# Low half of the weight split: ScalarE writes the negated high half and a GpSimd-queue accumulating DMA adds the staged weights, with `w_lo_ready` rescaled

A Trainium2 kernel in raw Bass, reviewed for correctness before it was run.

## The reference

~~~python
import math
import jax, jax.numpy as jnp
from jax import lax
import numpy as np
D_MODEL = 1024
BATCH = 1
SEQ = 512
DEPTH = 2
HEAD_DIM = 64
N_A_LAYERS = DEPTH // 2
N_B_LAYERS = DEPTH - N_A_LAYERS
FOX_HEADS = D_MODEL // HEAD_DIM
SWA_Q_HEADS = D_MODEL // HEAD_DIM
SWA_KV_HEADS = SWA_Q_HEADS // 8
SWA_GROUP = SWA_Q_HEADS // SWA_KV_HEADS
WINDOW = 128
Q_BLOCK = 128
D_FF = 4 * D_MODEL
N_BUCKETS = 32
REL_MAX_DIST = 128
NORM_EPS = 1e-6
kernel_name = "yoco_fox_swa_sink_hybrid"
def _rmsnorm(x, g):
    xf = x.astype(jnp.float32)
    y = xf * lax.rsqrt(jnp.mean(xf * xf, axis=-1, keepdims=True) + NORM_EPS)
    return (y * g.astype(jnp.float32)).astype(x.dtype)
def _t5_causal_bucket(dist):
    n = np.maximum(dist, 0)
    max_exact = N_BUCKETS // 2
    large = max_exact + (np.log(np.maximum(n, 1) / max_exact)
                         / np.log(REL_MAX_DIST / max_exact)
                         * (N_BUCKETS - max_exact)).astype(np.int32)
    large = np.minimum(large, N_BUCKETS - 1)
    return np.where(n < max_exact, n, large).astype(np.int32)
def _sq_relu_mlp(h, w_up, w_down):
    u = h @ w_up
    return (jnp.square(jax.nn.relu(u))) @ w_down
def _fox_attention(h, w_in, b_f, g_q, g_k, w_out):
    bsz, seq, _ = h.shape
    hw = FOX_HEADS * HEAD_DIM
    proj = h @ w_in
    q = _rmsnorm(proj[..., :hw].reshape(bsz, seq, FOX_HEADS, HEAD_DIM), g_q)
    k = _rmsnorm(proj[..., hw:2 * hw].reshape(bsz, seq, FOX_HEADS, HEAD_DIM), g_k)
    v = proj[..., 2 * hw:3 * hw].reshape(bsz, seq, FOX_HEADS, HEAD_DIM)
    log_f = jax.nn.log_sigmoid(proj[..., 3 * hw:].astype(jnp.float32)
                               + b_f.astype(jnp.float32))
    c = jnp.cumsum(log_f, axis=1).transpose(0, 2, 1)
    scale = HEAD_DIM ** -0.5
    outs = []
    for blk in range(seq // Q_BLOCK):
        t0, t1 = blk * Q_BLOCK, (blk + 1) * Q_BLOCK
        s = jnp.einsum('bqhd,bkhd->bhqk', q[:, t0:t1], k[:, :t1]).astype(jnp.float32) * scale
        s = s + c[:, :, t0:t1, None] - c[:, :, None, :t1]
        mask = np.arange(t1)[None, :] <= np.arange(t0, t1)[:, None]
        s = jnp.where(mask, s, -jnp.inf)
        p = jax.nn.softmax(s, axis=-1).astype(v.dtype)
        outs.append(jnp.einsum('bhqk,bkhd->bqhd', p, v[:, :t1]))
    o = jnp.concatenate(outs, axis=1).reshape(bsz, seq, hw)
    return o @ w_out
def _shared_kv(h, g_kv, w_kv, g_k):
    bsz, seq, _ = h.shape
    kvw = SWA_KV_HEADS * HEAD_DIM
    kv = _rmsnorm(h, g_kv) @ w_kv
    k = _rmsnorm(kv[..., :kvw].reshape(bsz, seq, SWA_KV_HEADS, HEAD_DIM), g_k)
    v = kv[..., kvw:].reshape(bsz, seq, SWA_KV_HEADS, HEAD_DIM)
    return k, v
def _band(x):
    bsz, seq = x.shape[:2]
    xb = x.reshape(bsz, seq // WINDOW, WINDOW, *x.shape[2:])
    prev = jnp.pad(xb[:, :-1], ((0, 0), (1, 0), (0, 0), (0, 0), (0, 0)))
    return jnp.concatenate([prev, xb], axis=2)
def _swa_sink_attention(h, w_q, g_q, k_band, v_band, sinks, rel_bias, w_out):
    bsz, seq, _ = h.shape
    nblk = seq // WINDOW
    q = _rmsnorm((h @ w_q).reshape(bsz, seq, SWA_Q_HEADS, HEAD_DIM), g_q)
    qb = q.reshape(bsz, nblk, WINDOW, SWA_KV_HEADS, SWA_GROUP, HEAD_DIM)
    s = jnp.einsum('bnqkgd,bnjkd->bnkgqj', qb, k_band).astype(jnp.float32) * (HEAD_DIM ** -0.5)
    dist = np.arange(WINDOW)[:, None] + WINDOW - np.arange(2 * WINDOW)[None, :]
    bias = rel_bias.astype(jnp.float32)[_t5_causal_bucket(dist)]
    bias = bias.transpose(2, 0, 1).reshape(SWA_KV_HEADS, SWA_GROUP, WINDOW, 2 * WINDOW)
    s = s + bias[None, None]
    valid = (dist >= 0) & (dist < WINDOW)
    blk_ok = (np.arange(nblk)[:, None] > 0) | (np.arange(2 * WINDOW)[None, :] >= WINDOW)
    mask = valid[None, :, :] & blk_ok[:, None, :]
    s = jnp.where(mask[None, :, None, None], s, -jnp.inf)
    sink = jnp.broadcast_to(
        sinks.astype(jnp.float32).reshape(1, 1, SWA_KV_HEADS, SWA_GROUP, 1, 1),
        s.shape[:-1] + (1,))
    p = jax.nn.softmax(jnp.concatenate([s, sink], axis=-1), axis=-1)[..., :-1]
    o = jnp.einsum('bnkgqj,bnjkd->bnqkgd', p.astype(v_band.dtype), v_band)
    return o.reshape(bsz, seq, SWA_Q_HEADS * HEAD_DIM) @ w_out
def setup_inputs(seed: int = 0) -> dict:
    key = jax.random.key(seed)
    ks = jax.random.split(key, 20)
    f32 = jnp.float32
    hw = FOX_HEADS * HEAD_DIM
    qw = SWA_Q_HEADS * HEAD_DIM
    kvw = SWA_KV_HEADS * HEAD_DIM
    def nrm(k, shape, fan_in):
        return jax.random.normal(k, shape, f32) * (fan_in ** -0.5)
    def gain(k, shape):
        return 1.0 + 0.05 * jax.random.normal(k, shape, f32)
    return {
        "x": jax.random.normal(ks[0], (BATCH, SEQ, D_MODEL), f32),
        "g_attn": gain(ks[1], (DEPTH, D_MODEL)),
        "g_mlp": gain(ks[2], (DEPTH, D_MODEL)),
        "w_in_a": nrm(ks[3], (N_A_LAYERS, D_MODEL, 3 * hw + FOX_HEADS), D_MODEL),
        "b_f": 3.0 + 0.5 * jax.random.normal(ks[4], (N_A_LAYERS, FOX_HEADS), f32),
        "gq_a": gain(ks[5], (N_A_LAYERS, HEAD_DIM)),
        "gk_a": gain(ks[6], (N_A_LAYERS, HEAD_DIM)),
        "w_out_a": nrm(ks[7], (N_A_LAYERS, hw, D_MODEL), hw),
        "g_kv": gain(ks[8], (D_MODEL,)),
        "w_kv": nrm(ks[9], (D_MODEL, 2 * kvw), D_MODEL),
        "gk_b": gain(ks[10], (HEAD_DIM,)),
        "w_q_b": nrm(ks[11], (N_B_LAYERS, D_MODEL, qw), D_MODEL),
        "gq_b": gain(ks[12], (N_B_LAYERS, HEAD_DIM)),
        "sinks": 0.5 * jax.random.normal(ks[13], (N_B_LAYERS, SWA_Q_HEADS), f32),
        "rel_bias": 0.2 * jax.random.normal(ks[14], (N_BUCKETS, SWA_Q_HEADS), f32),
        "w_out_b": nrm(ks[15], (N_B_LAYERS, qw, D_MODEL), qw),
        "w_up": nrm(ks[16], (DEPTH, D_MODEL, D_FF), D_MODEL),
        "w_down": nrm(ks[17], (DEPTH, D_FF, D_MODEL), D_FF),
    }
def reference(x, g_attn, g_mlp, w_in_a, b_f, gq_a, gk_a, w_out_a, g_kv, w_kv, gk_b,
              w_q_b, gq_b, sinks, rel_bias, w_out_b, w_up, w_down):
    h = x
    k_band = None
    v_band = None
    for layer in range(DEPTH):
        if layer < N_A_LAYERS:
            a = layer
            h = h + _fox_attention(_rmsnorm(h, g_attn[layer]), w_in_a[a], b_f[a],
                                   gq_a[a], gk_a[a], w_out_a[a])
        else:
            b = layer - N_A_LAYERS
            if b == 0:
                k_sh, v_sh = _shared_kv(h, g_kv, w_kv, gk_b)
                k_band, v_band = _band(k_sh), _band(v_sh)
            h = h + _swa_sink_attention(_rmsnorm(h, g_attn[layer]), w_q_b[b], gq_b[b],
                                        k_band, v_band, sinks[b], rel_bias, w_out_b[b])
        h = h + _sq_relu_mlp(_rmsnorm(h, g_mlp[layer]), w_up[layer], w_down[layer])
    return h
_drawn_inputs = setup_inputs
def setup_inputs(seed=0):
    import zlib
    import numpy as np
    out = dict(_drawn_inputs(seed))
    spreads = {}
    factors = {'gq_a': 3.57,
     'gk_a': 3.5,
     'g_kv': 5.081,
     'gk_b': 8.0,
     'gq_b': 8.0,
     'sinks': 64.0,
     'rel_bias': 3.375}
    for name, (base, spread) in spreads.items():
        noise = np.random.default_rng([zlib.crc32(name.encode()), seed]).standard_normal(out[name].shape)
        drawn = base * np.exp(spread * noise) if base else spread * noise
        out[name] = __import__('jax').numpy.asarray(drawn.astype(out[name].dtype))
    for name, factor in factors.items():
        out[name] = (out[name] * factor).astype(out[name].dtype)
    return out
~~~

## The kernel before

This version passed the check below.

Parts that the change does not touch are left out, as marked.

~~~python
from contextlib import ExitStack
import numpy as np
import concourse.bass as bass
from concourse import mybir
ALU = mybir.AluOpType
ACT = mybir.ActivationFunctionType
F32 = mybir.dt.float32
F32R = mybir.dt.float32r
AX_X = mybir.AxisListType.X
P = 128
D = 1024
T = 512
HD = 64
HEADS = 16
PAIRS = HEADS // 2
F = 4 * D
KC = D // P
TB = T // P
FH = F // 2 // P
WINDOW = 128
N_BUCKETS = 32
REL_MAX_DIST = 128
EPS = 1e-6
NEG = -1e30
UNIT = 2048
U_V = 0
U_PAIR = 4
U_OUT = [12, 53]
U_UP = [16, 32, 57, 73]
U_DOWN = [24, 40, 65, 81]
U_KV = 48
U_Q = 49
N_UNITS = 89
FILL_V, FILL_ATTN0, FILL_OUT_A, FILL_MLP0, FILL_KV, FILL_Q, FILL_OUT_B, FILL_MLP1 = range(8)
GAIN = {FILL_V: 0, FILL_ATTN0: 0, FILL_Q: 1, FILL_MLP0: 2, FILL_MLP1: 3, FILL_KV: 4}
C_IDENT, C_BLK, C_OND = 0, 128, 256
C_TEMP = 384
C_ANTI, C_ONES, C_MASKA, C_MASKT, C_HOT, C_NEG = 384, 512, 640, 768, 896, 1280
C_ALL = 1664
# ... lines 40 to 60 left out
def build(nc, x, g_attn, g_mlp, w_in_a, b_f, gq_a, gk_a, w_out_a, g_kv, w_kv, gk_b,
          w_q_b, gq_b, sinks, rel_bias, w_out_b, w_up, w_down, consts, out):
    with ExitStack() as ctx:
        base = nc.sbuf_base
        room = (nc.sbuf_bytes_remaining // 32) * 32
        ctx.enter_context(nc.sbuf_tensor("arena", [P, room // 4 - 8], F32))
# ... lines 67 to 75 left out
        def sem(name):
            return ctx.enter_context(nc.semaphore(name))
# ... lines 78 to 105 left out
        KB = 1024
# ... lines 107 to 152 left out
        ps = ctx.enter_context(nc.psum_tensor("ps", [P, 8, T], F32))
        ext = nc.dram_tensor("ext", [HEADS, 384], F32, kind="Internal").ap()
# ... lines 155 to 247 left out
        r_lo_ready = sem("r_lo_ready")
        fin_ready = sem("fin_ready")
        fin_turned = sem("fin_turned")
        out_copied = sem("out_copied")
        out_stored = [sem("out_stored0"), sem("out_stored1")]
        def after(eng, s, count):
            if not (isinstance(count, int) and count <= 0):
                eng.wait_ge(s, count)
        SCORE_BANKS = ((2, 3, 4), (5, 6, 7))
        V_BANKS = (0, 2, 4, 0)
        Q_BANKS = (0, 4, 0, 0, 0, 0, 0, 0)
        block = ctx.enter_context(nc.Block())
        @block.sync
        def _(sp):
            def slot_free(u):
                after(sp, w_lo_ready, u - 1)
            def load(u, s, src, **shape):
                slot_free(u)
                dst = stage[:, s, :].rearrange("p (k n) -> p k n", **shape)
                sp.dma_start(dst, src).then_inc(landed[s], 16)
            sp.dma_start(kept[:], consts[:, 0:C_TEMP]).then_inc(consts_landed, 16)
            w_in = w_in_a[0].rearrange("(k p) n -> p k n", p=P)
            for v in range(4):
                if v == 2:
                    sp.dma_start(ctemp[:], consts[:, C_TEMP:C_ALL]).then_inc(ctemp_landed, 16)
                load(U_V + v, (U_V + v) % 2, w_in[:, :, 2 * D + 256 * v:2 * D + 256 * v + 256], k=KC)
                if v == 0:
                    for b in range(TB):
                        sp.dma_start(x_in[:, b, :], x[0, b * P:(b + 1) * P, :]).then_inc(x_landed[b], 16)
                if v == 1:
                    sp.dma_start(rel[0:N_BUCKETS, :], rel_bias).then_inc(small_landed, 16)
                    sp.dma_start(sinkb[:], sinks[0].partition_broadcast(P)).then_inc(small_landed, 16)
                    sp.dma_start(g_in2[0:16, :], g_mlp.rearrange("l (k p) -> (l k) p", p=P)).then_inc(small_landed, 16)
                    sp.dma_start(g_in2[16:24, :], g_kv.rearrange("(k p) -> k p", p=P)).then_inc(small_landed, 16)
                    for n, g in enumerate((gq_a[0], gk_a[0], gq_b[0], gk_b)):
                        sp.dma_start(g_in2[24 + n:25 + n, :].rearrange("o (t d) -> o t d", t=2),
                                     g[None, None, :].to_broadcast([1, 2, HD])).then_inc(small_landed, 16)
                    sp.wait_ge(wf_zero, 2)
                    sp.dma_start(bf[0:HEADS, :], b_f[0].rearrange("(h o) -> h o", o=1)).then_inc(wf_landed, 16)
                    sp.dma_start(wf[:, :, 0:HEADS], w_in[:, :, 3 * D:3 * D + HEADS]).then_inc(wf_landed, 16)
            def load_pair(i, s):
                slot_free(U_PAIR + i)
                dst = stage[:, s, :].rearrange("p (t k n) -> p t k n", t=2, k=KC)
                for t in range(2):
                    sp.dma_start(dst[:, t], w_in[:, :, bass.ds(i * P + t * D, P)]).then_inc(landed[s], 16)
            with sp.Fori(0, PAIRS // 2) as i:
                for j in range(2):
                    load_pair(2 * i + j, (U_PAIR + j) % 2)
            def load_out(which, w):
                src = w.rearrange("(k p) n -> p k n", p=P)
# ... lines 298 to 301 left out
            def load_mlp(d):
                layer, half = d // 2, d % 2
                up = w_up[layer].rearrange("(k p) n -> p k n", p=P)
                with sp.Fori(0, 4) as i:
                    for j in range(2):
                        u = U_UP[d] + j
                        load(u + 2 * i, u % 2, up[:, :, bass.ds(i * 512 + 256 * j + half * (F // 2), 256)], k=KC)
                down = w_down[layer, half * (F // 2):(half + 1) * (F // 2), :].rearrange("(k p) n -> p k n", p=P)
                with sp.Fori(0, 4) as i:
                    for j in range(2):
                        u = U_DOWN[d] + j
                        load(u + 2 * i, u % 2, down[:, :, bass.ds(i * 256 + 128 * j, P)], k=FH)
            load_out(0, w_out_a[0])
            load_mlp(0)
            sp.wait_ge(xn_ready, KC * (FILL_OUT_A + 1))
            sp.wait_ge(bias_row_stored, 16)
            hank_src = bass.AP(ext.tensor, 0, [[1, P], [384, HEADS], [1, 2 * WINDOW]])
            sp.dma_start(hank[:], hank_src).then_inc(hank_landed, 16)
            load_mlp(1)
            load(U_KV, U_KV % 2, w_kv.rearrange("(k p) n -> p k n", p=P), k=KC)
            wq = w_q_b[0].rearrange("(k p) n -> p k n", p=P)
            for v in range(4):
                load(U_Q + v, (U_Q + v) % 2, wq[:, :, 256 * v:256 * v + 256], k=KC)
            load_out(1, w_out_b[0])
            load_mlp(2)
            load_mlp(3)
            dst = out[0].rearrange("(b p) n -> p b n", p=P)
            for n in range(KC):
                sp.wait_ge(out_copied, n + 1)
                sp.dma_start(dst[:, :, n * P:(n + 1) * P], out_sb[:, n % 2]).then_inc(out_stored[n % 2], 16)
            for s in range(2):
                sp.wait_ge(out_stored[s], 16 * KC // 2)
        @block.gpsimd
        def _(pool):
            nc.gpsimd.memset(wf[:], 0.0).then_inc(wf_zero, 1)
            def low(u, s):
                pool.wait_ge(w_hi_ready, u + 1)
                for q in range(4):
                    c = slice(q * UNIT // 4, (q + 1) * UNIT // 4)
                    ins = nc.gpsimd.tensor_tensor(w_lo[:, s, c], stage[:, s, c], w_hi[:, s, c].bitcast(F32),
                                                  ALU.subtract)
                ins.then_inc(w_lo_ready, 1)
            def low_squares(lo, hi, t, ready, count, split):
                pool.wait_ge(ready, count)
                nc.gpsimd.tensor_tensor(lo[:], sqt[:, t, :], hi[:].bitcast(F32), ALU.subtract).then_inc(split, 1)
            def fox_squares(i, t):
                low_squares(fox_sq_lo, fox_sq_hi, t, fox_squared, 2 * i + t + 1, fox_squares_split)
            with pool.Fori(0, U_PAIR // 2 + 1) as i:
                low(2 * i, 0)
                low(2 * i + 1, 1)
            def fox_step(i, s):
                fox_squares(i, 0)
                low(U_PAIR + i + 1, s)
                fox_squares(i, 1)
            fox_step(1, 0)
            with pool.Fori(1, PAIRS // 2) as t:
                fox_step(2 * t, 1)
                fox_step(2 * t + 1, 0)
            low(U_PAIR + PAIRS + 1, 1)
            with pool.Fori((U_PAIR + PAIRS + 2) // 2, (U_Q + 1) // 2) as i:
                low(2 * i, 0)
                low(2 * i + 1, 1)
            low(U_Q + 1, (U_Q + 1) % 2)
            pool.wait_ge(hankel_hi_ready, 1)
            for half in range(2):
                heads = slice(half * HEADS // 2, (half + 1) * HEADS // 2)
                nc.gpsimd.tensor_tensor(hk_lo[:, heads, :], hank[:, heads, :], hk_hi[:, heads, :].bitcast(F32),
                                        ALU.subtract).then_inc(hankel_lo_ready, 1)
                if half == 0:
                    low(U_Q + 2, (U_Q + 2) % 2)
            for j in range(PAIRS - 2):
                low_squares(swa_sq_lo, swa_sq_hi, 0, swa_squared, j + 4, swa_squares_split)
                if j % 2 == 1:
                    u = U_Q + 3 + j // 2
                    low(u, u % 2)
            u = U_Q + PAIRS // 2 + 2
            low(u, u % 2)
            assert (u + 1) % 2 == 0
            with pool.Fori((u + 1) // 2, N_UNITS // 2) as i:
                low(2 * i, 0)
                low(2 * i + 1, 1)
            low(N_UNITS - 1, 0)
        @block.scalar
        def _(act):
            def split(count, u, s):
                act.wait_ge(landed[s], 16 * count)
                after(act, w_used, u - 1)
                nc.scalar.activation(w_hi[:, s, :], stage[:, s, :], ACT.Copy).then_inc(w_hi_ready, 1)
            act.preload_act_table_set("natural_log_exp_and_others")
            act.dma_start(g_in[:], g_attn.rearrange("l (k p) -> (l k) p", p=P)).then_inc(gain_landed, 16)
            def norm_square(q, h_base, c, slot):
                act.wait_ge(h_written, h_base + c + 1)
                after(act, norm_accumulated, 9 * q + c if not (q == 0 and isinstance(c, int) and c < 2) else 0)
                src = hT[:, bass.ds(c, 1), :].rearrange("p a n -> p (a n)")
                nc.scalar.activation(sqt[:, slot, :], src, ACT.Square).then_inc(norm_squared, 1)
            def norm_rstd(q):
                act.wait_ge(norm_summed, q + 1)
                nc.scalar.activation(rst[:, 0, :], ps[:, 7, :], ACT.Ln, bias=EPS).then_inc(norm_ln_step, 1)
                act.wait_ge(norm_ln_step, 2 * q + 1)
                nc.scalar.activation(rst[:, 0, :], rst[:, 0, :], ACT.Exp, scale=-0.5).then_inc(norm_ln_step, 1)
                act.wait_ge(norm_ln_step, 2 * q + 2)
                nc.scalar.activation(sqt[:, 0, :], rst[:, 0, :], ACT.Square).then_inc(norm_rstd_ready, 1)
            def fill_hi():
                for c in range(KC):
# ... lines 406 to 410 left out
                    nc.scalar.activation(xn_hi[:, c, :], x_hat[:, c, :], ACT.Identity,
                                         scale=gains[:, c:c + 1]).then_inc(xn_hi_ready, 1)
            def h_hi(fill, h_base, c):
                act.wait_ge(h_written, h_base + c + 1)
                src = hT[:, bass.ds(c, 1), :].rearrange("p a n -> p (a n)")
                dst = xn_hi[:, bass.ds(c, 1), :].rearrange("p a n -> p (a n)")
                nc.scalar.activation(dst, src, ACT.Identity,
                                     scale=gains[:, bass.ds(8 * GAIN[fill] + c, 1)]).then_inc(xn_hi_ready, 1)
            split(1, 0, 0)
            act.wait_ge(constants_ready, 1)
            for c in range(KC):
                h_hi(FILL_V, 0, c)
                if 2 <= c < 6:
                    if c == 2:
                        act.wait_ge(landed[1], 16)
                    quarter = slice((c - 2) * UNIT // 4, (c - 1) * UNIT // 4)
                    ins = nc.scalar.activation(w_hi[:, 1, quarter], stage[:, 1, quarter], ACT.Copy)
                    if c == 5:
                        ins.then_inc(w_hi_ready, 1)
            for c in range(KC):
                norm_square(0, 0, c, c % 2)
                if c == 3:
                    split(2, 2, 0)
            norm_rstd(0)
            split(2, 3, 1)
            act.wait_ge(bias_row_ready, 1)
            act.dma_start(ext, ext_sb[:]).then_inc(bias_row_stored, 16)
            split(2 + 2, 4, 0)
            fill_hi()
            split(2 + 2, 5, 1)
            act.wait_ge(gate_projected, 1)
            act.wait_ge(bias_row_stored, 16)
# ... lines 443 to 445 left out
            act.wait_ge(gate_scalar_step, 2)
            nc.scalar.activation(ct[:, 1, :], ct[:, 1, :], ACT.Exp, scale=-1.0).then_inc(gate_scalar_step, 1)
            act.wait_ge(gate_scalar_step, 3)
            nc.scalar.activation(ct[:, 1, :], ct[:, 1, :], ACT.Ln, bias=1.0).then_inc(gate_scalar_step, 1)
            def fox_square(i, t):
                if t == 0:
                    act.wait_ge(fox_q_projected, i + 1)
                else:
                    act.wait_ge(w_used, U_PAIR + i + 1)
                after(act, fox_normed, 2 * i - 1 + t)
                nc.scalar.activation(raw[:, t, :], ps[:, t, :], ACT.Copy)
                ins = nc.scalar.activation(sqt[:, t, :], ps[:, t, :], ACT.Square)
                if not (isinstance(i, int) and i == 0):
# ... lines 459 to 461 left out
            def fox_rstd(i, t):
                act.wait_ge(fox_summed, 2 * i + t + 1)
                nc.scalar.activation(rst[:, t, :], ps[:, t, :], ACT.Ln, bias=EPS).then_inc(fox_ln_step, 1)
                act.wait_ge(fox_ln_step, 4 * i + 2 * t + 1)
                nc.scalar.activation(rst[:, t, :], rst[:, t, :], ACT.Exp, scale=-0.5).then_inc(fox_ln_step, 1)
                act.wait_ge(fox_ln_step, 4 * i + 2 * t + 2)
                nc.scalar.activation(sqt[:, t, :], rst[:, t, :], ACT.Square).then_inc(fox_rstd_ready, 1)
            def fox_hi(i):
                act.wait_ge(fox_normed, 2 * i + 2)
                for e in range(2):
                    after(act, fox_scores_done, 2 * i - 1 + e)
                    own = slice(64 * e, 64 * e + 64)
                    nc.scalar.activation(qk_hi[own, :, e, :], qkn[own], ACT.Copy).then_inc(fox_hi_ready, 1)
            def fox_cross(i):
                for e in range(2):
                    own, other = slice(64 * e, 64 * e + 64), slice(64 - 64 * e, 128 - 64 * e)
                    nc.scalar.activation(qk_x[own, 0, e, :], qkn[own, 0, :], ACT.Copy)
                    nc.scalar.activation(qk_x[other, 1, e, :], qkn[own, 1, :], ACT.Copy).then_inc(fox_cross_ready, 1)
            def fox_exp(j, e):
                act.wait_ge(fox_scores_done, 2 * j + e + 1)
# ... lines 482 to 490 left out
            def reciprocal(dst, den, done, n):
                nc.scalar.activation(dst, den, ACT.Ln).then_inc(done, 1)
                act.wait_ge(done, 2 * n + 1)
                nc.scalar.activation(dst, dst, ACT.Exp, scale=-1.0).then_inc(done, 1)
            def fox_den(j):
                for e in range(2):
# ... lines 497 to 519 left out
            def out_hi(which, ready, c):
                act.wait_ge(ready, 2 * c + 2)
                nc.scalar.activation(o_hi[which][:, c, :], o_t[:, c, :], ACT.Copy).then_inc(xn_hi_ready, 1)
            fox_step(1, 2 + 4, 0)
            with act.Fori(1, 3) as t:
# ... lines 525 to 529 left out
            SLOT = 5
# ... lines 531 to 572 left out
            def query_hi(c):
                if c < KC - 1:
                    act.wait_ge(kv_chunk_used, c + 1)
                else:
                    act.wait_ge(w_used, U_KV + 1)
                h_hi(FILL_Q, 24, c)
            for c in range(2):
# ... lines 580 to 590 left out
            def swa_rstd(m):
# ... lines 592 to 594 left out
                act.wait_ge(swa_ln_step, 2 * m + 1)
                nc.scalar.activation(q_rst[:], q_rst[:], ACT.Exp, scale=-0.5).then_inc(swa_ln_step, 1)
                act.wait_ge(swa_ln_step, 2 * m + 2)
                nc.scalar.activation(sqt[:, 0, :], q_rst[:], ACT.Square).then_inc(swa_rstd_ready, 1)
# ... lines 599 to 632 left out
            act.wait_ge(hank_landed, 16)
            nc.scalar.activation(hk_hi[:], hank[:], ACT.Copy).then_inc(hankel_hi_ready, 1)
            swa_square(1, q_raw[:, 0, :])
            act.wait_ge(swa_normed, 1)
# ... lines 637 to 667 left out
            for n in range(KC):
# ... lines 669 to 671 left out
                if n >= 1:
# ... lines 673 to 675 left out
                    nc.scalar.activation(out_sb[:, turn_out % 2], ps[:, 6 + turn_out % 2, :].rearrange(
                        "p (b n) -> p b n", b=TB), ACT.Copy).then_inc(out_copied, 1)
            act.wait_ge(fin_turned, KC)
            act.wait_ge(out_stored[1], 16 * (KC // 2 - 1))
            nc.scalar.activation(out_sb[:, 1], ps[:, 7, :].rearrange("p (b n) -> p b n", b=TB),
                                 ACT.Copy).then_inc(out_copied, 1)
        @block.vector
        def _(dve):
            V = nc.vector
# ... lines 685 to 687 left out
            def norm_add(q, c, slot):
                dve.wait_ge(norm_squared, KC * q + c + 1)
                dve.wait_ge(norm_accumulated, 9 * q + c + 1)
                V.tensor_tensor(acc, acc, sqt[:, slot, :], ALU.add).then_inc(norm_accumulated, 1)
            def newton(square, mean_square, y, refined, count):
                V.scalar_tensor_tensor(out=square, in0=mean_square, scalar=EPS, in1=square, op0=ALU.add,
# ... lines 694 to 707 left out
            def h_lo(fill, c):
                dve.wait_ge(xn_hi_ready, KC * fill + c + 1)
                one = [t[:, bass.ds(c, 1), :].rearrange("p a n -> p (a n)") for t in (hT, xn_hi, xn_lo)]
                V.scalar_tensor_tensor(out=one[2], in0=one[0], scalar=gains[:, bass.ds(8 * GAIN[fill] + c, 1)],
                                       in1=one[1].bitcast(F32), op0=ALU.mult, op1=ALU.subtract).then_inc(xn_ready, 1)
            def out_lo(which, fill, c):
                dve.wait_ge(xn_hi_ready, KC * fill + c + 1)
                V.tensor_tensor(o_lo[which][:, c, :], o_t[:, c, :], o_hi[which][:, c, :].bitcast(F32),
                                ALU.subtract).then_inc(xn_ready, 1)
            for c in range(KC):
                dve.wait_ge(x_turned, c + 1)
# ... lines 719 to 725 left out
            V.tensor_tensor(ext_sb[:], ps[0:HEADS, 6, 0:384], ctemp[0:HEADS, C_NEG - C_TEMP:C_NEG - C_TEMP + 384],
                            ALU.add).then_inc(bias_row_ready, 1)
            norm_refine(0)
            for c in range(KC):
# ... lines 730 to 738 left out
            dve.wait_ge(wf_split, 1)
            V.tensor_tensor(wf_lo[:], wf[:], wf_hi[:].bitcast(F32), ALU.subtract).then_inc(wf_split, 1)
            dve.wait_ge(ctemp_landed, 16)
            for dst, src in ((ident_r, ident), (blk_r, blk), (anti_r, C_ANTI), (ones_r, C_ONES), (maskA_r, C_MASKA), (maskT_r, C_MASKT)):
# ... lines 743 to 774 left out
            V.scalar_tensor_tensor(out=ct[:, 1, :], in0=ct[:, 0, :], scalar=0.0, in1=ct[:, 1, :],
                                   op0=ALU.min, op1=ALU.subtract).then_inc(gate_vector_step, 1)
            dve.wait_ge(gate_vector_step, 2)
            V.tensor_tensor_scan(out=ct[:, 2, :], data0=ct[:, 3, :], data1=ct[:, 1, :], initial=0.0,
                                 op0=ALU.mult, op1=ALU.subtract).then_inc(gate_vector_step, 1)
            dve.wait_ge(gate_vector_step, 3)
            V.tensor_copy(c_split[0:32, :], ct[0:32, 2, :]).then_inc(gate_vector_step, 1)
            dve.wait_ge(gate_vector_step, 4)
            V.tensor_tensor(c_split[32:64, :], ct[0:32, 2, :], c_split[0:32, :].bitcast(F32),
                            ALU.subtract).then_inc(gate_vector_step, 1)
            dve.wait_ge(gate_vector_step, 5)
            def fox_c(i):
# ... lines 787 to 802 left out
            def fox_lo(i):
                for e in range(2):
# ... lines 805 to 807 left out
                    V.tensor_tensor(qk_x[own, 1, e, :], qkn[own, 1, :], qk_hi[own, 1, e, :].bitcast(F32),
                                    ALU.subtract).then_inc(fox_lo_ready, 1)
            def fox_max(j):
                for e in range(2):
# ... lines 812 to 822 left out
            def reciprocal(y, den, refined, n):
                V.scalar_tensor_tensor(out=den, in0=den, scalar=-1.0, in1=y, op0=ALU.mult, op1=ALU.mult
                                       ).then_inc(refined, 1)
                dve.wait_ge(refined, 2 * n + 1)
                V.scalar_tensor_tensor(out=y, in0=den, scalar=2.0, in1=y, op0=ALU.add, op1=ALU.mult).then_inc(refined, 1)
                dve.wait_ge(refined, 2 * n + 2)
            def fox_out(j):
# ... lines 830 to 862 left out
            def add_chunk(bank, c):
                dst = hT[:, bass.ds(c, 1), :].rearrange("p a n -> p (a n)")
                V.tensor_tensor(dst, dst, ps[:, bank, :], ALU.add).then_inc(h_written, 1)
            def add_out(which, q, fill):
                acc_zero()
# ... lines 868 to 876 left out
            def mlp_up(d):
                scale = rst[:, 0:1, :].to_broadcast([P, 2, T])
                with dve.Fori(0, 4) as t:
                    for j in range(2):
# ... lines 881 to 889 left out
                        V.tensor_tensor(r_lo[:, bass.ds(2 * i, 2), :], sqt[:],
                                        r_hi[:, bass.ds(2 * i, 2), :].bitcast(F32), ALU.subtract).then_inc(r_lo_ready, 1)
                        dve.wait_ge(r_lo_ready, 8 * d + i + 1)
            def mlp_down(d, q=None, fill=None):
# ... lines 894 to 925 left out
            def swa_lo(i):
# ... lines 927 to 931 left out
                ins.then_inc(swa_lo_ready, 1)
            dve.wait_ge(w_used, U_KV + 1)
            swa_raw(0, 1, qkn[:, 1, :])
            for c in range(5, KC):
# ... lines 936 to 972 left out
            def swa_den(j):
                for e in range(2):
                    dve.wait_ge(swa_out_done, 2 * j + e + 1)
                    dve.wait_ge(swa_sinks_ready, 2 * j + e + 1)
                    own, other = slice(64 * e, 64 * e + 64), slice(64 - 64 * e, 128 - 64 * e)
                    V.tensor_tensor(qkn[own, 1, :], ps[other, 6 + e, :], psink[e][other, :], ALU.add).then_inc(swa_den_ready, 1)
            def swa_out(j):
                dve.wait_ge(swa_recip_step, 2 * j + 2)
# ... lines 981 to 1007 left out
            for n in range(KC):
                dve.wait_ge(w_used, U_DOWN[3] + n + 1)
                after(dve, fin_turned, n - 1)
                V.tensor_tensor(qkn[:, n % 2, :], hT[:, n, :], ps[:, 4 + n % 2, :], ALU.add).then_inc(fin_ready, 1)
        @block.tensor
        def _(pe):
# ... lines 1014 to 1021 left out
            for b in range(TB):
                pe.wait_ge(x_landed[b], 16)
                for c in range(KC):
                    if b == 0 and c == KC - 1:
                        pe.wait_ge(constants_ready, 1)
                    ins = nc.tensor.transpose(ps[:, c, b * P:(b + 1) * P], x_in[:, b, c * P:(c + 1) * P], ident)
                    if b == TB - 1:
                        ins.then_inc(x_turned, 1)
            def norm_sum(q):
                pe.wait_ge(norm_accumulated, 9 * q + 9)
                mm(ps[:, 7, :], ones_d, acc, start=True, stop=True).then_inc(norm_summed, 1)
            pe.wait_ge(h_written, 2)
            for v in range(4):
                u = U_V + v
                s = u % 2
                pe.wait_ge(w_lo_ready, u + 1)
                if v == 3:
                    pe.wait_ge(v_stored, 1)
                wh = w_hi[:, s, :].rearrange("p (k n) -> p k n", k=KC)
                wl = w_lo[:, s, :].rearrange("p (k n) -> p k n", k=KC)
                for k in range(KC):
                    if v == 0:
                        pe.wait_ge(xn_ready, k + 1)
                    if (v, k) == (1, 5):
                        pe.wait_ge(ctemp_landed, 16)
                        pe.wait_ge(small_landed, 16 * 8)
                        mm(ps[0:HEADS, 6, 0:384], rel[0:N_BUCKETS, :],
                           ctemp[0:N_BUCKETS, C_HOT - C_TEMP:C_HOT - C_TEMP + 384], start=True, stop=True).then_inc(bias_row_made, 1)
                    if (v, k) == (1, 6):
                        norm_sum(0)
                    if (v, k) == (2, 3):
# ... lines 1053 to 1058 left out
                    for b in range(TB):
                        o = ps[:, V_BANKS[v] + b // 2, 256 * (b % 2):256 * (b % 2) + 256]
                        xs = slice(b * P, (b + 1) * P)
                        ins = three(o, xn_hi[:, k, xs], xn_lo[:, k, xs], wh[:, k, :], wl[:, k, :],
                                    k == 0 and b % 2 == 0, k == KC - 1 and b % 2 == 1)
                    if v == 3 and k < KC - 1:
                        ins.then_inc(v_chunk_used, 1)
                ins.then_inc(w_used, 1)
            pe.wait_ge(wf_split, 2)
            pe.wait_ge(constants_ready, 3)
            for k in range(KC):
                pe.wait_ge(xn_ready, KC * FILL_ATTN0 + k + 1)
                ins = three(ps[:, 6, :], wf_hi[:, k, :], wf_lo[:, k, :], xn_hi[:, k, :], xn_lo[:, k, :],
                            k == 0, k == KC - 1)
            ins.then_inc(gate_projected, 1)
            pe.wait_ge(v_stored, 4)
            def proj_pair(i, s, t, sum_before=None):
                if t == 0:
                    pe.wait_ge(w_lo_ready, U_PAIR + i + 1)
                after(pe, fox_rstd_refined, 4 * i - 3 + 2 * t)
                wh = w_hi[:, s, :].rearrange("p (t k n) -> p t k n", t=2, k=KC)
                wl = w_lo[:, s, :].rearrange("p (t k n) -> p t k n", t=2, k=KC)
                for k in range(KC):
                    if k == 2 and sum_before is not None:
                        fox_sum(*sum_before)
                    ins = three(ps[:, t, :], wh[:, t, k], wl[:, t, k], xn_hi[:, k, :], xn_lo[:, k, :], k == 0, k == KC - 1)
                ins.then_inc(w_used if t else fox_q_projected, 1)
            def fox_sum(i, t):
                if isinstance(i, int) and i == 0:
                    pe.wait_ge(fox_squared, t + 1)
                    mm(ps[:, t, :], blk, sqt[:, t, :], start=True, stop=True).then_inc(fox_summed, 1)
                else:
                    pe.wait_ge(fox_squares_split, 2 * i + t - 1)
                    mm(ps[:, t, :], blk_r[:], fox_sq_hi[:], start=True, stop=False)
# ... lines 1093 to 1113 left out
            def fox_scores(j):
                pe.wait_ge(fox_lo_ready, 2 * j + 2)
                pe.wait_ge(fox_cross_ready, 2 * j + 2)
                for e in range(2):
                    pe.wait_ge(fox_diag_ready, 2 * j + e + 1)
                    b0, b1, b2 = SCORE_BANKS[e]
                    for kb, bank, c0, start in ((0, b0, 0, True), (3, b1, 0, True), (1, b1, P, False), (2, b2, 0, True)):
                        n = (TB - kb) * P
                        o = ps[:, bank, c0:c0 + n]
                        ks, qs = slice(kb * P, (kb + 1) * P), slice(kb * P, T)
                        mm(o, qk_hi[:, 1, e, ks], qk_hi[:, 0, e, qs], start=start, stop=False)
                        mm(o, qk_x[:, 1, e, ks], qk_x[:, 0, e, qs], start=False, stop=False)
# ... lines 1126 to 1141 left out
            pe.wait_ge(ones_ready, 2)
            proj_pair(0, 0, 0)
            proj_pair(0, 0, 1, (0, 0))
            def fox_step(i, s):
                proj_pair(i, s, 0, (0, 1) if isinstance(i, int) and i == 1 else None)
                fox_max_scores(i - 1)
                proj_pair(i, s, 1, (i, 0))
                fox_scores(i - 1)
                fox_sum(i, 1)
                fox_pv(i - 1)
            fox_step(1, 1)
            with pe.Fori(1, 4) as t:
                fox_step(2 * t, 0)
                fox_step(2 * t + 1, 1)
            def unit_d(u, s, banks, fill=None, k_waits=False, m=(xn_hi, xn_lo)):
                pe.wait_ge(w_lo_ready, u + 1)
                wh = w_hi[:, s, :].rearrange("p (k n) -> p k n", k=KC)
                wl = w_lo[:, s, :].rearrange("p (k n) -> p k n", k=KC)
                for k in range(KC):
                    if k_waits:
                        pe.wait_ge(xn_ready, KC * fill + k + 1)
                    for n in range(2):
                        ins = three(ps[:, banks + n, :], wh[:, k, n * P:(n + 1) * P], wl[:, k, n * P:(n + 1) * P],
                                    m[0][:, k, :], m[1][:, k, :], k == 0, k == KC - 1)
                ins.then_inc(w_used, 1)
            def out_piece(which, j, halves, steps):
                u = U_OUT[which] + j
                fill = [FILL_OUT_A, FILL_OUT_B][which]
                wh = w_hi[:, u % 2, :].rearrange("p (k n) -> p k n", k=KC)
                wl = w_lo[:, u % 2, :].rearrange("p (k n) -> p k n", k=KC)
                for k in steps:
                    pe.wait_ge(w_lo_ready, u + 1)
                    pe.wait_ge(xn_ready, KC * fill + k + 1)
                    for n in halves:
                        ins = three(ps[:, 2 * j + n, :], wh[:, k, n * P:(n + 1) * P], wl[:, k, n * P:(n + 1) * P],
                                    o_hi[which][:, k, :], o_lo[which][:, k, :], k == 0, k == KC - 1)
                if steps[-1] == KC - 1:
                    ins.then_inc(w_used, 1)
            def proj_out_rest(which):
                h_base = [8, 32][which]
                u = U_OUT[which]
                for j in range(2, 4):
                    pe.wait_ge(h_written, h_base + 2 * (j - 1))
                    unit_d(u + j, (u + j) % 2, 2 * (j % 2), m=(o_hi[which], o_lo[which]))
            def mlp_up(d, fill, k_waits, q=None):
                u = U_UP[d]
                if q is not None:
                    pe.wait_ge(h_written, 14 if d == 0 else 38)
                unit_d(u, u % 2, 0, fill, k_waits)
                if q is not None:
                    norm_sum(q)
                    pe.wait_ge(h_written, 16 if d == 0 else 40)
                unit_d(u + 1, (u + 1) % 2, 2)
                with pe.Fori(1, 4) as t:
                    for j in range(2):
                        pe.wait_ge(u_ready, 8 * d + 2 * t + j - 1)
                        unit_d(u + j + 2 * t, (u + j) % 2, 2 * j)
            def down_unit(u, s, bank, d=None):
                pe.wait_ge(w_lo_ready, u + 1)
                wh = w_hi[:, s, :].rearrange("p (k n) -> p k n", k=FH)
                wl = w_lo[:, s, :].rearrange("p (k n) -> p k n", k=FH)
                for k in range(FH):
                    if d is not None and k % 2 == 0:
                        pe.wait_ge(r_lo_ready, 8 * d + k // 2 + 1)
                    ins = three(ps[:, bank, :], wh[:, k, :], wl[:, k, :], r_hi[:, k, :], r_lo[:, k, :],
                                k == 0, k == FH - 1)
                ins.then_inc(w_used, 1)
            H_BASE = [16, 24, 40, 48]
            def mlp_down(d):
                u = U_DOWN[d]
                pe.wait_ge(h_written, H_BASE[d])
                down_unit(u, u % 2, 4, d)
                down_unit(u + 1, (u + 1) % 2, 5)
                with pe.Fori(1, 4) as t:
# ... lines 1216 to 1220 left out
            out_piece(0, 0, both, range(0, 3))
            fox_max_scores(PAIRS - 1)
            out_piece(0, 0, both, range(3, 5))
            fox_scores(PAIRS - 1)
            fox_pv(PAIRS - 1)
            out_piece(0, 0, both, range(5, 7))
            out_piece(0, 1, both, range(0, 3))
            out_piece(0, 0, both, range(7, 8))
            out_piece(0, 1, both, range(3, 8))
            proj_out_rest(0)
            mlp_up(0, FILL_MLP0, True, 1)
            mlp_down(0)
            mlp_up(1, FILL_MLP0, False)
            mlp_down(1)
            s = U_KV % 2
            pe.wait_ge(w_lo_ready, U_KV + 1)
            wh = w_hi[:, s, :].rearrange("p (k n) -> p k n", k=KC)
            wl = w_lo[:, s, :].rearrange("p (k n) -> p k n", k=KC)
            for k in range(KC):
                if k == 3:
                    norm_sum(2)
                pe.wait_ge(xn_ready, KC * FILL_KV + k + 1)
                three(ps[:, 1, :], wh[:, k, 0:P], wl[:, k, 0:P], xn_hi[:, k, :], xn_lo[:, k, :], k == 0, k == KC - 1)
                ins = three(ps[:, 2, :], wh[:, k, P:2 * P], wl[:, k, P:2 * P], xn_hi[:, k, :], xn_lo[:, k, :],
                            k == 0, k == KC - 1)
                ins.then_inc(kv_chunk_used if k < KC - 1 else w_used, 1)
            def swa_proj(i, k_waits=False, sum_before=None, ks=range(KC)):
                v, n = i // 2, i % 2
                u = U_Q + v
                s = u % 2
                if n == 0:
                    pe.wait_ge(w_lo_ready, u + 1)
                if i != 1:
                    after(pe, swa_raw_ready, {0: 0, 2: 2}.get(i, i + 1))
                bank = Q_BANKS[i]
                wh = w_hi[:, s, :].rearrange("p (k n) -> p k n", k=KC)
                wl = w_lo[:, s, :].rearrange("p (k n) -> p k n", k=KC)
                for k in ks:
                    if k_waits:
                        pe.wait_ge(xn_ready, KC * FILL_Q + k + 1)
                    if sum_before is not None and k == sum_before[1]:
                        swa_sum(sum_before[0])
                    ins = three(ps[:, bank, :], wh[:, k, n * P:(n + 1) * P], wl[:, k, n * P:(n + 1) * P],
                                xn_hi[:, k, :], xn_lo[:, k, :], k == 0, k == KC - 1)
                if ks[-1] == KC - 1:
                    ins.then_inc(w_used if n else swa_q_projected, 1)
            def swa_sum(m):
# ... lines 1268 to 1376 left out
_INS = ["x", "g_attn", "g_mlp", "w_in_a", "b_f", "gq_a", "gk_a", "w_out_a", "g_kv", "w_kv", "gk_b",
        "w_q_b", "gq_b", "sinks", "rel_bias", "w_out_b", "w_up", "w_down"]
def kernel(**inputs):
# ... lines 1380 to 1385 left out
    for name in _INS + ["shape_consts"]:
        a = shape_constants() if name == "shape_consts" else _np.ascontiguousarray(inputs[name])
        arrays[f"in_{name}"] = a
        args.append(nc.dram_tensor(f"in_{name}", a.shape, _mybir.dt.from_np(a.dtype), kind="ExternalInput").ap())
    out = nc.dram_tensor("out", (1, T, D), _mybir.dt.float32, kind="ExternalOutput").ap()
# ... lines 1391 to 1394 left out
~~~

## The change

Each streamed weight unit is split into a rounded high part `w_hi` and a residual `w_lo` for the three-product matmuls. The change takes the four GpSimd subtracts per unit off the Pool cores. ScalarE now writes `w_hi` and also the negated rounded copy into `w_lo`, and one accumulating DMA on the Pool queue adds `stage` to it, leaving `stage - w_hi`. Because a DMA completes with 16 increments, every wait on `w_lo_ready` is scaled by 16.

~~~diff
--- before.py
+++ after.py
@@ -259,9 +259,9 @@
         block = ctx.enter_context(nc.Block())
         @block.sync
         def _(sp):
             def slot_free(u):
-                after(sp, w_lo_ready, u - 1)
+                after(sp, w_lo_ready, 16 * (u - 1))
             def load(u, s, src, **shape):
                 slot_free(u)
                 dst = stage[:, s, :].rearrange("p (k n) -> p k n", **shape)
                 sp.dma_start(dst, src).then_inc(landed[s], 16)
@@ -335,13 +335,9 @@
         def _(pool):
             nc.gpsimd.memset(wf[:], 0.0).then_inc(wf_zero, 1)
             def low(u, s):
                 pool.wait_ge(w_hi_ready, u + 1)
-                for q in range(4):
-                    c = slice(q * UNIT // 4, (q + 1) * UNIT // 4)
-                    ins = nc.gpsimd.tensor_tensor(w_lo[:, s, c], stage[:, s, c], w_hi[:, s, c].bitcast(F32),
-                                                  ALU.subtract)
-                ins.then_inc(w_lo_ready, 1)
+                pool.dma_start(w_lo[:, s, :], stage[:, s, :], accum_op=ALU.add).then_inc(w_lo_ready, 16)
             def low_squares(lo, hi, t, ready, count, split):
                 pool.wait_ge(ready, count)
                 nc.gpsimd.tensor_tensor(lo[:], sqt[:, t, :], hi[:].bitcast(F32), ALU.subtract).then_inc(split, 1)
             def fox_squares(i, t):
@@ -385,9 +381,10 @@
         def _(act):
             def split(count, u, s):
                 act.wait_ge(landed[s], 16 * count)
                 after(act, w_used, u - 1)
-                nc.scalar.activation(w_hi[:, s, :], stage[:, s, :], ACT.Copy).then_inc(w_hi_ready, 1)
+                nc.scalar.activation(w_hi[:, s, :], stage[:, s, :], ACT.Copy)
+                nc.scalar.activation(w_lo[:, s, :], stage[:, s, :], ACT.Copy, scale=-1.0).then_inc(w_hi_ready, 1)
             act.preload_act_table_set("natural_log_exp_and_others")
             act.dma_start(g_in[:], g_attn.rearrange("l (k p) -> (l k) p", p=P)).then_inc(gain_landed, 16)
             def norm_square(q, h_base, c, slot):
                 act.wait_ge(h_written, h_base + c + 1)
@@ -423,9 +420,10 @@
                 if 2 <= c < 6:
                     if c == 2:
                         act.wait_ge(landed[1], 16)
                     quarter = slice((c - 2) * UNIT // 4, (c - 1) * UNIT // 4)
-                    ins = nc.scalar.activation(w_hi[:, 1, quarter], stage[:, 1, quarter], ACT.Copy)
+                    nc.scalar.activation(w_hi[:, 1, quarter], stage[:, 1, quarter], ACT.Copy)
+                    ins = nc.scalar.activation(w_lo[:, 1, quarter], stage[:, 1, quarter], ACT.Copy, scale=-1.0)
                     if c == 5:
                         ins.then_inc(w_hi_ready, 1)
             for c in range(KC):
                 norm_square(0, 0, c, c % 2)
@@ -1033,9 +1031,9 @@
             pe.wait_ge(h_written, 2)
             for v in range(4):
                 u = U_V + v
                 s = u % 2
-                pe.wait_ge(w_lo_ready, u + 1)
+                pe.wait_ge(w_lo_ready, 16 * (u + 1))
                 if v == 3:
                     pe.wait_ge(v_stored, 1)
                 wh = w_hi[:, s, :].rearrange("p (k n) -> p k n", k=KC)
                 wl = w_lo[:, s, :].rearrange("p (k n) -> p k n", k=KC)
@@ -1073,9 +1071,9 @@
             ins.then_inc(gate_projected, 1)
             pe.wait_ge(v_stored, 4)
             def proj_pair(i, s, t, sum_before=None):
                 if t == 0:
-                    pe.wait_ge(w_lo_ready, U_PAIR + i + 1)
+                    pe.wait_ge(w_lo_ready, 16 * (U_PAIR + i + 1))
                 after(pe, fox_rstd_refined, 4 * i - 3 + 2 * t)
                 wh = w_hi[:, s, :].rearrange("p (t k n) -> p t k n", t=2, k=KC)
                 wl = w_lo[:, s, :].rearrange("p (t k n) -> p t k n", t=2, k=KC)
                 for k in range(KC):
@@ -1153,9 +1151,9 @@
             with pe.Fori(1, 4) as t:
                 fox_step(2 * t, 0)
                 fox_step(2 * t + 1, 1)
             def unit_d(u, s, banks, fill=None, k_waits=False, m=(xn_hi, xn_lo)):
-                pe.wait_ge(w_lo_ready, u + 1)
+                pe.wait_ge(w_lo_ready, 16 * (u + 1))
                 wh = w_hi[:, s, :].rearrange("p (k n) -> p k n", k=KC)
                 wl = w_lo[:, s, :].rearrange("p (k n) -> p k n", k=KC)
                 for k in range(KC):
                     if k_waits:
@@ -1169,9 +1167,9 @@
                 fill = [FILL_OUT_A, FILL_OUT_B][which]
                 wh = w_hi[:, u % 2, :].rearrange("p (k n) -> p k n", k=KC)
                 wl = w_lo[:, u % 2, :].rearrange("p (k n) -> p k n", k=KC)
                 for k in steps:
-                    pe.wait_ge(w_lo_ready, u + 1)
+                    pe.wait_ge(w_lo_ready, 16 * (u + 1))
                     pe.wait_ge(xn_ready, KC * fill + k + 1)
                     for n in halves:
                         ins = three(ps[:, 2 * j + n, :], wh[:, k, n * P:(n + 1) * P], wl[:, k, n * P:(n + 1) * P],
                                     o_hi[which][:, k, :], o_lo[which][:, k, :], k == 0, k == KC - 1)
@@ -1196,9 +1194,9 @@
                     for j in range(2):
                         pe.wait_ge(u_ready, 8 * d + 2 * t + j - 1)
                         unit_d(u + j + 2 * t, (u + j) % 2, 2 * j)
             def down_unit(u, s, bank, d=None):
-                pe.wait_ge(w_lo_ready, u + 1)
+                pe.wait_ge(w_lo_ready, 16 * (u + 1))
                 wh = w_hi[:, s, :].rearrange("p (k n) -> p k n", k=FH)
                 wl = w_lo[:, s, :].rearrange("p (k n) -> p k n", k=FH)
                 for k in range(FH):
                     if d is not None and k % 2 == 0:
@@ -1232,9 +1230,9 @@
             mlp_down(0)
             mlp_up(1, FILL_MLP0, False)
             mlp_down(1)
             s = U_KV % 2
-            pe.wait_ge(w_lo_ready, U_KV + 1)
+            pe.wait_ge(w_lo_ready, 16 * (U_KV + 1))
             wh = w_hi[:, s, :].rearrange("p (k n) -> p k n", k=KC)
             wl = w_lo[:, s, :].rearrange("p (k n) -> p k n", k=KC)
             for k in range(KC):
                 if k == 3:
@@ -1248,9 +1246,9 @@
                 v, n = i // 2, i % 2
                 u = U_Q + v
                 s = u % 2
                 if n == 0:
-                    pe.wait_ge(w_lo_ready, u + 1)
+                    pe.wait_ge(w_lo_ready, 16 * (u + 1))
                 if i != 1:
                     after(pe, swa_raw_ready, {0: 0, 2: 2}.get(i, i + 1))
                 bank = Q_BANKS[i]
                 wh = w_hi[:, s, :].rearrange("p (k n) -> p k n", k=KC)
~~~

## The check

The check is the build for the chip, then a run in the instruction-level simulator with its race detector on. The run must end, and the outputs must be finite and agree with the reference within bounds. The ways it can end:

A. it passes
B. a data race: two accesses to the same memory (SBUF, PSUM or DRAM) that nothing orders, a PSUM bank conflict among them
C. a semaphore race: a wait that different increments can meet, or an increment or clear that is not ordered with a wait and can change what the wait sees
D. deadlock or hang: instructions wait on each other for ever, whether the build finds the cycle, the simulator stops, or the run times out
E. NaN or inf turns up in an output or on the way
F. wrong values: finite, but they differ from the reference by more than the check allows
G. a read of memory that was never written or still holds another tile's data, or an access out of bounds
H. the build refuses the kernel: no space, an operand or instruction that the hardware rules do not allow, or a check of the builder such as low-precision accumulation
I. the chip stops the program with an error

## The review, before the run

**Semaphore `w_lo_ready` (least trusted).** It used to be raised by 1 from in-order Pool instructions. Now each `low` issues `pool.dma_start(w_lo[:, s, :], stage[:, s, :], accum_op=ALU.add).then_inc(w_lo_ready, 16)`. All 89 units and both slots share this one semaphore.

The question is whether DMA u+1 can be in flight before DMA u is complete. Pool waits only for `pool.wait_ge(w_hi_ready, u + 1)` and never for its own earlier DMA. ScalarE's split of unit u+1 waits for `landed` and for `w_used >= u`, so units 0..u-1 are consumed but unit u need not be.

At the start, unit 0 is split by `split(1, 0, 0)`. Unit 1 is split in quarters during `h_hi` steps 2 to 5, with no wait on `w_used` or `w_lo_ready`. Pool can therefore issue DMA 0 and DMA 1 back to back.

PE's first wait is `pe.wait_ge(w_lo_ready, 16 * (u + 1))`, which is 16. Ten increments from DMA 0 plus six from DMA 1 also make 16, and then PE reads a `w_lo[:, 0]` that is only partly updated. SP's `after(sp, w_lo_ready, 16 * (u - 1))` for unit 2 has the same hole: it may overwrite `stage[:, 0]` while DMA 0 still reads it.

The pattern recurs for later pairs: DMA 2 needs `w_used >= 1`, which does not place it after PE's wait for 32. The Trainium skill's "DMA: Bandwidth & Descriptors" states that SDMA engines finish independently, that the same queue does not order completions, and that each in-flight slot needs its own semaphore. The kernel follows that elsewhere with `landed[s]`, `out_stored[n % 2]` and `x_landed[b]`. `small_landed` is shared, but its reader waits for the full 16 * 8.

**Build legality of the DMA.** `stage` is used as F32. `w_lo` is most likely F32R, since it feeds the same matmuls as `w_hi`, which needs `.bitcast(F32)`. The DMA then both casts and accumulates. The same skill page allows each on the GpSimd queue and says nothing about the combination. A refusal is possible, as is a builder check on the producers of F32R matmul operands.

**Ordering of `w_hi` and `w_lo` writes: safe.** Only the second activation increments `w_hi_ready`. Both run in order on ScalarE, and the old code already relied on this with the `raw` copy before the `sqt` square. The accumulate reads `w_lo` after `w_hi_ready`, so it does not read unwritten bytes.

**Reuse of `w_lo`: safe.** ScalarE now writes it after `after(act, w_used, u - 1)`, so PE has finished unit u-2 in that slot. Unit 1 has no earlier user.

**Coverage: complete in the code shown.** Pool's `low` calls cover 0–5, 6, 7–12, 13, 14–49, 50, 51, 52–54, 55, 56–87 and 88, which is 89 units. The final count is 1424. The visible waits on `w_lo_ready` in SP and PE are all scaled by 16. Loop-dependent counts such as `16 * count` were already used on `landed`.

**Deadlock: none found.** Every threshold equals 16 times the number of completed units, and the dependency shape is unchanged. Pool no longer blocks on the subtract, which only loosens it.

**Numerics: sound if ordered.** Rounding is symmetric in sign, so `-round(stage) + stage` is the old residual. A scale of -1.0 is an ordinary ScalarE operand. No new source of NaN appears.

**Shapes: fine.** Both DMA sides are [128, 2048] slices of 4-byte elements, without repeated destination elements.

The least trusted place is the single `w_lo_ready` raised by overlapping DMAs. The detector should see a wait that increments of DMA u and DMA u+1 can both meet. If it ignores that, the `stage` or `w_lo` overlap may appear as a data race.

Chances: A 9%, B 10%, C 57%, D 2%, E 1%, F 3%, G 1%, H 16%, I 1%.

Forecast: C.

## The result

The version failed with a semaphore race.

~~~text
SemaphoreRace: Pool (I-536) increments semaphore 111:w_lo_ready from 16 to 32 and is not ordered after SP (I-142)'s wait for it >= 16, which can be met by Pool (I-532) (incremented it to 16) and also by this update: on hardware the wait may pass after either.
~~~

## The repair

A later version passed the same check. Against the failing version:

~~~diff
--- before.py
+++ after.py
@@ -329,57 +329,58 @@
             for n in range(KC):
                 sp.wait_ge(out_copied, n + 1)
                 sp.dma_start(dst[:, :, n * P:(n + 1) * P], out_sb[:, n % 2]).then_inc(out_stored[n % 2], 16)
             for s in range(2):
                 sp.wait_ge(out_stored[s], 16 * KC // 2)
         @block.gpsimd
         def _(pool):
             nc.gpsimd.memset(wf[:], 0.0).then_inc(wf_zero, 1)
             def low(u, s):
+                after(pool, w_lo_ready, 16 * u)
                 pool.wait_ge(w_hi_ready, u + 1)
                 pool.dma_start(w_lo[:, s, :], stage[:, s, :], accum_op=ALU.add).then_inc(w_lo_ready, 16)
             def low_squares(lo, hi, t, ready, count, split):
                 pool.wait_ge(ready, count)
                 nc.gpsimd.tensor_tensor(lo[:], sqt[:, t, :], hi[:].bitcast(F32), ALU.subtract).then_inc(split, 1)
             def fox_squares(i, t):
                 low_squares(fox_sq_lo, fox_sq_hi, t, fox_squared, 2 * i + t + 1, fox_squares_split)
-            with pool.Fori(0, U_PAIR // 2 + 1) as i:
+            for i in range(0, U_PAIR // 2 + 1):
                 low(2 * i, 0)
                 low(2 * i + 1, 1)
             def fox_step(i, s):
                 fox_squares(i, 0)
                 low(U_PAIR + i + 1, s)
                 fox_squares(i, 1)
             fox_step(1, 0)
-            with pool.Fori(1, PAIRS // 2) as t:
+            for t in range(1, PAIRS // 2):
                 fox_step(2 * t, 1)
                 fox_step(2 * t + 1, 0)
             low(U_PAIR + PAIRS + 1, 1)
-            with pool.Fori((U_PAIR + PAIRS + 2) // 2, (U_Q + 1) // 2) as i:
+            for i in range((U_PAIR + PAIRS + 2) // 2, (U_Q + 1) // 2):
                 low(2 * i, 0)
                 low(2 * i + 1, 1)
             low(U_Q + 1, (U_Q + 1) % 2)
             pool.wait_ge(hankel_hi_ready, 1)
             for half in range(2):
                 heads = slice(half * HEADS // 2, (half + 1) * HEADS // 2)
                 nc.gpsimd.tensor_tensor(hk_lo[:, heads, :], hank[:, heads, :], hk_hi[:, heads, :].bitcast(F32),
                                         ALU.subtract).then_inc(hankel_lo_ready, 1)
                 if half == 0:
                     low(U_Q + 2, (U_Q + 2) % 2)
             for j in range(PAIRS - 2):
                 low_squares(swa_sq_lo, swa_sq_hi, 0, swa_squared, j + 4, swa_squares_split)
                 if j % 2 == 1:
                     u = U_Q + 3 + j // 2
                     low(u, u % 2)
             u = U_Q + PAIRS // 2 + 2
             low(u, u % 2)
             assert (u + 1) % 2 == 0
-            with pool.Fori((u + 1) // 2, N_UNITS // 2) as i:
+            for i in range((u + 1) // 2, N_UNITS // 2):
                 low(2 * i, 0)
                 low(2 * i + 1, 1)
             low(N_UNITS - 1, 0)
         @block.scalar
         def _(act):
             def split(count, u, s):
                 act.wait_ge(landed[s], 16 * count)
                 after(act, w_used, u - 1)
                 nc.scalar.activation(w_hi[:, s, :], stage[:, s, :], ACT.Copy)
~~~

## Which parts matter

Each of these was run through the same check:

- only the part of the repair at lines 338 to 338 (from `pool.wait_ge(w_hi_ready, u + 1)`) of the failing version: passed the check
- only the part of the repair at lines 345 to 345 (from `with pool.Fori(0, U_PAIR // 2 + 1) as i:`) of the failing version: failed with a semaphore race, as before
- only the part of the repair at lines 353 to 353 (from `with pool.Fori(1, PAIRS // 2) as t:`) of the failing version: failed with a semaphore race, as before
- only the part of the repair at lines 357 to 357 (from `with pool.Fori((U_PAIR + PAIRS + 2) // 2, (U_Q + 1) // 2) as i:`) of the failing version: failed with a semaphore race, as before
- only the part of the repair at lines 376 to 376 (from `with pool.Fori((u + 1) // 2, N_UNITS // 2) as i:`) of the failing version: failed with a semaphore race, as before

## Why

**The fault.** `low` used to end in a Pool subtract that raised `w_lo_ready` by 1. It now issues `pool.dma_start(w_lo[:, s, :], stage[:, s, :], accum_op=ALU.add).then_inc(w_lo_ready, 16)`. The only wait in `low` in front of it is `pool.wait_ge(w_hi_ready, u + 1)`, which says that ScalarE has split unit u. It says nothing about the DMA of unit u-1. All 89 units raise the same semaphore, so two DMAs in flight can add to it in any mixture.

**The message, counted out.**
1. In the code shown, only `low` raises `w_lo_ready`. The first trip of `with pool.Fori(0, U_PAIR // 2 + 1) as i:` calls `low(0, 0)` and then `low(1, 1)`. The step to 16 (I-532) is therefore the DMA of unit 0, and the step from 16 to 32 (I-536) is the DMA of unit 1.
2. SP waits in `after(sp, w_lo_ready, 16 * (u - 1))`. Units 0 and 1 give counts of -16 and 0, which `after` skips. Unit 2 gives 16. Later units give more, so I-142 is the wait before unit 2 is loaded into `stage[:, 0, :]`.
3. Unit 1 needs no progress from SP's wait. Its load skips the wait, and ScalarE splits it in quarters after `act.wait_ge(landed[1], 16)`. Pool may then issue the DMA of unit 1 while that of unit 0 is still running.
4. A value of 16 can therefore be made partly of unit 1's increments, and SP's wait does not prove that unit 0 is done. This is what "on hardware the wait may pass after either" reports.

If SP passes early, unit 2 overwrites `stage[:, 0, :]` while the DMA of unit 0 still reads it. PE's wait for 16 in the first V unit has the same weakness by the same count. The message names only SP's wait.

The earlier version had the same waits at one sixteenth of the counts and passed. What changed is that increments of consecutive units no longer come from compute instructions that one engine runs in order, but from DMAs, whose increments can mix while two are in flight.

**The repair.** The added line `after(pool, w_lo_ready, 16 * u)` is sufficient: alone it passed the check. Pool now issues the DMA of unit u only when all 16·u increments of the earlier units have arrived. One DMA at most is in flight on this semaphore, so a value of 16·(u + 1) can only mean that units 0 to u are complete.

SP's wait is still not placed before unit 1's DMA, and need not be. That DMA can no longer supply the first 16. This cures the fault: every wait on `w_lo_ready` in SP and PE gets the meaning its count assumes.

The line adds no deadlock, because the DMA awaited was issued earlier and no later Pool instruction is needed to finish it.

**Parts that do nothing for this fault.** Turning the four `pool.Fori` loops into Python `for` loops puts no wait between two DMAs; all four together without the added line were not run. Each of those hunks alone failed with a semaphore race, and the added line passed with all four loops left as `Fori`. There `16 * u` is a loop expression, so `after` emits a wait even on the first trip of the first loop, for the value 0.

**Not settled.** No run shows why the loops were unrolled, nor what the serial wait costs in time. One semaphore per slot, as `landed[s]` has, would be another way to separate the two DMAs (not run).

## On a chip

It could do harm on a chip: SP could overwrite `stage[:, 0, :]`, or PE could read a partly updated `w_lo`, giving wrong numbers without an error. This rests on the Trainium skill's page "DMA: Bandwidth & Descriptors", which reports stale data on trn2 when two DMAs in flight share a semaphore; this kernel was not run on a chip.

## The review in hindsight

The review was right in letter and cause. The deciding step was asking what stands between two consecutive DMAs: "Pool waits only for `pool.wait_ge(w_hi_ready, u + 1)` and never for its own earlier DMA." It then showed that unit 1 can be split without any wait on `w_used` or `w_lo_ready`, and worked the value out: ten increments of one DMA and six of the other also make 16.

It led with PE's wait and gave SP's wait for unit 2 as "the same hole"; the tool reported SP's.

Its second suspicion, that the build might refuse an accumulating DMA into `w_lo`, carried 16%. The passing version keeps that DMA unchanged, so the build accepts it, and the negate-and-add numerics hold as the review judged.

## What to carry to other kernels

When a compute instruction is replaced by a DMA, multiplying the waits by 16 is only half of the change. Check also that the increments of consecutive transfers cannot mix where a wait takes less than their full total: look for a wait on the previous DMA's full count before the next is issued, or a semaphore for each transfer in flight. A wait on the producer of the DMA's input, such as `w_hi_ready` here, does not by itself order one DMA after another.
